# A change to a kernel

A Trainium2 kernel in raw Bass. Each change is traced through the code before it is run; then its result is given, and at the end why.

## The inputs

From the reference program:

~~~python
D_MODEL = 1024
BATCH = 1
SEQ = 256
DEPTH = 2
N_HEADS = 8
N_KV_HEADS = 2
HEAD_DIM = 64
ATTN_WIDTH = N_HEADS * HEAD_DIM
KV_WIDTH = N_KV_HEADS * HEAD_DIM
WINDOW = 128
BLOCK = 128
ROPE_DIM = HEAD_DIM // 4
ROPE_THETA = 500000.0
CONV_WIDTH = D_MODEL - ATTN_WIDTH
CONV_K = 3
MIX_WIDTH = ATTN_WIDTH + CONV_WIDTH
IN_WIDTH = ATTN_WIDTH + 2 * KV_WIDTH + 3 * CONV_WIDTH
SPLITS = (ATTN_WIDTH, ATTN_WIDTH + KV_WIDTH, ATTN_WIDTH + 2 * KV_WIDTH,
          ATTN_WIDTH + 2 * KV_WIDTH + CONV_WIDTH, ATTN_WIDTH + 2 * KV_WIDTH + 2 * CONV_WIDTH)
N_EXPERT_GROUPS = 4
EXPERTS_PER_GROUP = 8
N_EXPERTS = N_EXPERT_GROUPS * EXPERTS_PER_GROUP
TOP_K = 2
D_EXPERT = 512
MOE_BLOCK = 256
EPS = 1e-6
NEG_INF = -1e30
HEAD_DIM_2 = 128
ATTN_WIDTH_2 = N_HEADS * HEAD_DIM_2
IDX_HEADS = 16
IDX_DIM = 64
TOPK_MAX = 256
Q_BLOCK = 128
D_RNN = 1408
RNN_BLOCKS = 16
RNN_BLOCK_DIM = D_RNN // RNN_BLOCKS
CONV_WIDTH_2 = 4
LRU_C = 8.0
ROPE_THETA_2 = 10000.0
NORM_EPS = 1e-6
def setup_inputs(seed=0):
    out = dict(first_inputs(seed))
    for name, value in second_inputs(seed + 1).items():
        if name != "x":
            out[name + "_2"] = value
    return out
def setup_inputs(seed=0):
    import zlib
    import numpy as np
    out = dict(_drawn_inputs(seed))
    spreads = {}
    factors = {'attn_sink': 8.0,
     'norm_conv_out': 3.192,
     'b_router_group': 6.436,
     'b_router_expert': 4.127,
     'norm_g_2': 2.76,
     'conv_b_2': 3.291,
     'b_rg_2': 8.0,
     'b_ig_2': 8.0,
     'final_g_2': 2.78}
    for name, (base, spread) in spreads.items():
        noise = np.random.default_rng([zlib.crc32(name.encode()), seed]).standard_normal(out[name].shape)
        drawn = base * np.exp(spread * noise) if base else spread * noise
        out[name] = __import__('jax').numpy.asarray(drawn.astype(out[name].dtype))
    for name, factor in factors.items():
        out[name] = (out[name] * factor).astype(out[name].dtype)
    return out
~~~

## The kernel

This version passes the check below. Parts that the changes do not touch are left out, as marked.

~~~python
from contextlib import ExitStack
import numpy as np
import concourse.bass as bass
from concourse import mybir
# ... lines 5 to 10 stand in the diff
P = 128
SEQ = 256
NT = SEQ // P
D = 1024
KD = D // P
# ... lines 16 to 19 left out
HEADS = 8
HD1 = 64
KVH = 2
QW = HEADS * HD1
KVW = KVH * HD1
CW = D - QW
ROT1 = 8
GROUPS = 4
PER_GROUP = 8
NE = GROUPS * PER_GROUP
DE = 512
FE = DE // P
SLOTS = 64
ROUNDS = SEQ // SLOTS
ROUTER_W = GROUPS + NE
HD2 = 128
IH = 16
ID = 64
TOPK = min(256, SEQ // 4)
RNN = 1408
# ... lines 40 to 49 left out
MB2 = MA2 + D
BETWEEN = 2 * DEPTH
SECOND = BETWEEN + 1
# ... lines 53 to 58 stand in the diff
SLOT_F = 4096
BANKS = 8
IDLE_START, IDLE_EXPERTS, IDLE_MIXER, IDLE_BETWEEN, IDLE_ROUTER, IDLE_PICKS = 16, 16, 4, 36, 22, 4
# ... lines 62 to 72 left out
NROPE1 = NT * (HEADS + KVH) * ROT1
# ... lines 74 to 76 left out
BESIDE_HEAD = [[("u", 1), ("gc", 2)], [("u", 2)], [("gc", 3)], [("u", 3), ("gb", 0)], [("gb", 1), ("gb", 2)], [("gb", 3)],
# ... lines 78 to 81 left out
    for layer in range(DEPTH):
# ... lines 83 to 97 left out
    for layer in range(DEPTH):
# ... lines 99 to 121 left out
class Steps:
# ... lines 123 to 127 left out
    def __call__(self, ins, sem=None):
        sem = sem or self.own
# ... lines 130 to 135 left out
    def settle(self):
        if self.last is not None:
            self.eng.wait_ge(*self.last)
def program(nc, x_in, cols_in, rows_in, rope1_in, gains_in, router_in, w_in, w_out, w_gate, w_up, w_down,
            positions, w_in2, w_lru, w_oa, w_or, w_o, out):
    with ExitStack() as ctx:
        def sem(name):
# ... lines 143 to 149 stand in the diff
        ident = ctx.enter_context(nc.sbuf_tensor("ident", [P, P], F32))
        ones = ctx.enter_context(nc.sbuf_tensor("ones", [P, P], F32))
        zeros = ctx.enter_context(nc.sbuf_tensor("zeros", [P, P], F32))
        before = ctx.enter_context(nc.sbuf_tensor("before", [P, P], F32))
        iota_i = ctx.enter_context(nc.sbuf_tensor("iota_i", [P, SLOTS], I32))
        iota_f = ctx.enter_context(nc.sbuf_tensor("iota_f", [P, SLOTS], F32))
        cols = ctx.enter_context(nc.sbuf_tensor("cols", [P, DEPTH, NCOLS], F32))
        rows = ctx.enter_context(nc.sbuf_tensor("rows", [P, DEPTH * (ROUTER_W + HEADS) + INV2], F32))
        gain = ctx.enter_context(nc.sbuf_tensor("gain", [P, D], F32))
        ang = ctx.enter_context(nc.sbuf_tensor("ang", [P, NT, INV2], F32))
        cos2 = ctx.enter_context(nc.sbuf_tensor("cos2", [P, NT, INV2], F32))
        sin2 = ctx.enter_context(nc.sbuf_tensor("sin2", [P, NT, INV2], F32))
        pos_i = ctx.enter_context(nc.sbuf_tensor("pos_i", [P, NT], I32))
        pos_f = ctx.enter_context(nc.sbuf_tensor("pos_f", [P, NT], F32))
        decay = ctx.enter_context(nc.sbuf_tensor("decay", [P, DEPTH, RT], F32))
        lam_t = ctx.enter_context(nc.sbuf_tensor("lam_t", [P, 4, DEPTH, RT], F32))
        power = ctx.enter_context(nc.sbuf_tensor("power", [P, 4], F32))
        stat = ctx.enter_context(nc.sbuf_tensor("stat", [P, 64], F32))
        small = ctx.enter_context(nc.sbuf_tensor("small", [P, 15, NT, NE], F32))
# ... lines 169 to 171 left out
        WORK = 18240
        with nc.sbuf_tensor("work", [P, WORK], F32) as work:
            pass
        top = {}
        def carve(phase, *shape):
            n = int(np.prod(shape))
            at = top.get(phase, 0)
            top[phase] = at + n
            assert top[phase] <= WORK, (phase, top[phase])
            v = work[:, at:at + n]
            if len(shape) == 2:
                v = v.rearrange("p (a b) -> p a b", a=shape[0])
            if len(shape) == 3:
                v = v.rearrange("p (a b c) -> p a b c", a=shape[0], b=shape[1])
            return v
        window = carve("keep1", NT, SEQ)
        cos1 = carve("keep1", NROPE1)
        sin1 = carve("keep1", NROPE1)
        w_router = carve("keep1", KD, ROUTER_W)
# ... lines 191 to 209 stand in the diff
        hid = carve("moe", DE)
        hidT = carve("moe", FE * P)
# ... lines 212 to 223 stand in the diff
            return xg[:, half * KD // 2:(half + 1) * KD // 2].rearrange("p a b -> p (a b)")
        xr = carve("b2", RT, SEQ + TAPS2 - 1)
        top["b2"] += -top["b2"] % 8
        at_xc = top["b2"]
        xc = carve("b2", RT, SEQ)
        ra = carve("b2", RT, SEQ)
        at_ui = top["b2"]
        ui = carve("b2", RT, SEQ)
        qT = carve("b2", HEADS, SEQ)
        at_kT = top["b2"]
        kT = carve("b2", HEADS, SEQ)
        roped_at = top["b2"]
        roped = carve("b2", 4, 512)
        bias2 = carve("b2", 3 * P)
        iw = carve("b2", NT, IH)
        top["idx"] = roped_at
        carve("idx", 2, 512)
        wk = carve("idx", 2, 3 * P)
        top["att"] = 0
        s2 = carve("att", 2, 3 * P)
        pT2 = carve("att", 2, 3 * P)
        assert top["att"] <= RT * (SEQ + 3)
        tanh_a = xr.rearrange("p a b -> p (a b)")[:, 0:RT * SEQ].rearrange("p (a b) -> p a b", a=RT)
        merged = xc.rearrange("p a b -> p (a b)")[:, 0:KD * SEQ].rearrange("p (a b) -> p a b", a=KD)
        ra_words, ui_words = (z.rearrange("p a b -> p (a b)") for z in (ra, ui))
        iqT = ra_words[:, 0:IH // 2 * SEQ].rearrange("p (a b) -> p a b", a=IH // 2)
        ga_all = iqT
# ... lines 251 to 269 stand in the diff
        stream = ctx.enter_context(nc.sbuf_tensor("stream", [P, KD, 2, SEQ], F32R))
        hT_hi, hT_lo = stream[:, :, 0], stream[:, :, 1]
        w_hi = ctx.enter_context(nc.sbuf_tensor("w_hi", [P, CHUNKS, 512], F32R))
        w_lo = ctx.enter_context(nc.sbuf_tensor("w_lo", [P, CHUNKS, 512], F32R))
        banks = [ctx.enter_context(nc.psum_tensor(f"bank{b}", [P, 512], F32)) for b in range(BANKS)]
# ... lines 275 to 293 left out
        conv_sq = sem("conv_sq")
# ... lines 295 to 303 left out
        tables2_ready = sem("tables2_ready")
        lam_in = sem("lam_in")
        lam_exp = sem("lam_exp")
# ... lines 307 to 315 stand in the diff
        hT_lo_ready = sem("hT_lo_ready")
        chunk_hi = sem("chunk_hi")
        chunk_lo = sem("chunk_lo")
# ... lines 319 to 341 left out
        def hT_part(j):
            return hT[:, 4 * (j % 2):4 * (j % 2) + 4, j // 2 * P:(j // 2 + 1) * P]
        def uses(name):
            return TILE[name] // BANKS + 1
        def full(eng, name):
            eng.wait_ge(psum_full[TILE[name] % BANKS], uses(name))
        def emptied(eng, name):
            eng.wait_ge(psum_read[TILE[name] % BANKS], uses(name))
        def col(layer, name, k, rows_=slice(0, P)):
            a, n = COLS[name]
            return cols[rows_, layer, a + k:a + k + 1]
# ... lines 353 to 363 stand in the diff
                     + [("in", XR2, 512), ("in", XR2 + 512, 512), ("in", XR2 + 1024, 384)]
                     + [("in", V2, 512), ("in", V2 + 512, 512)]
                     + [("lru", 0, NBP * P), ("lru", 1, NBP * P)]
                     + [("in", GR2, 512), ("in", GR2 + 512, 512), ("in", GR2 + 1024, 384)]
                     + [("in", GA2, 512), ("in", GA2 + 512, 512)]
                     + [(kind, c0 + c, 256) for c in range(0, D, 256) for kind, c0 in (("in", MB2), ("or", 0))]
                     + [(kind, c0 + c, 256) for c in range(0, D, 256) for kind, c0 in (("in", MA2), ("oa", 0))]
# ... lines 371 to 377 left out
        def piece(slot, k, n):
            if slot < RING2:
                words = ring[:, slot, 0:k * n]
            elif slot < RING:
                words = ring_tail[:, slot - RING2, 0:k * n]
            else:
                words = extra[:, slot - RING, 0:k * n]
            return words.rearrange("p (k n) -> p k n", k=k)
        def arrive2(eng, layer, j):
            at = layer * NB2 + j
            kind, _, n = B2_PIECES[j]
            eng.wait_ge(w_loaded["b2"][at % RING2], 16 * (at // RING2 + 1))
# ... lines 390 to 395 left out
        SPLIT = ([(PROPE + c // 2, ("rope", c + 1), KD * 512) for c in range(2, 12, 2)]
# ... lines 397 to 410 left out
        MARKED0 = [sum(chunks_of(z) - (SPLIT[z][1] is not None) for z in range(q)) for q in range(len(SPLIT) + 1)]
        def chunk(layer, q, c):
            return layer * CHUNK0[-1] + CHUNK0[q] + c
        def chunk_left(eng, g):
# ... lines 415 to 417 left out
            if tile is not None and c == chunks_of(q) - 1:
                full(eng, (tile[0], layer, tile[1]))
# ... lines 420 to 426 left out
        PER_BANK = MOE_TILES // MOE_BANKS
        PER_PAIR = 6
        TURN = 4 * PER_PAIR
# ... lines 430 to 435 stand in the diff
        block = ctx.enter_context(nc.Block())
        @block.sync
        def _(sp):
            for t in range(NT):
                sp.dma_start(x[:, t], x_in[t * P:(t + 1) * P]).then_inc(x_loaded[t], 16)
# ... lines 441 to 447 stand in the diff
                    slot = mixer_piece(j)
                    if j == RING:
                        full(sp, ("q", layer, 1))
                    elif layer > 0:
                        left_by_experts(layer - 1, slot)
                    src = (w_in if kind == "in" else w_out)[layer].rearrange("(k p) n -> p k n", p=P)
                    if j == 0:
                        ks = slice(0, KD // 2)
# ... lines 456 to 463 stand in the diff
                    dst = piece(slot, FE, D)
                else:
                    src = (w_gate if idx % 2 == 0 else w_up)[layer].rearrange("e (p k) n -> e p k n", p=P)
# ... lines 467 to 482 stand in the diff
                    g = ((i + 1) % GROUPS) * PER_GROUP
                    for n in range(TURN):
# ... lines 485 to 491 stand in the diff
                mixer(layer)
                last_turn = experts(layer)
            for layer in range(DEPTH):
                for j, (kind, c0, n) in enumerate(B2_PIECES):
                    at = layer * NB2 + j
                    slot = at % RING2
                    if at < RING2:
                        left_by_experts(DEPTH - 1, slot)
                    else:
                        nm, last = B2_LAST[(at - RING2) % NB2]
                        full(sp, (nm, (at - RING2) // NB2, last))
                    if kind == "lru":
                        dst, src = ring[:, slot, 0:n], w_lru[layer, c0]
                    elif kind == "or":
                        dst = piece(slot, RT, n)
                        src = w_or[layer].rearrange("(k p) n -> p k n", p=P)[:, :, c0:c0 + n]
                    else:
                        w = {"in": w_in2, "oa": w_oa, "o": w_o}[kind]
                        dst = piece(slot, KD, n)
                        src = w[layer].rearrange("(k p) n -> p k n", p=P)[:, :, c0:c0 + n]
                    sp.dma_start(dst, src).then_inc(w_loaded["b2"][slot], 16)
            for t in range(NT):
                sp.wait_ge(h_ready, NT * FINAL + t + 1)
                sp.dma_start(out[t * P:(t + 1) * P], h[:, t]).then_inc(out_stored, 16)
            sp.wait_ge(out_stored, 16 * NT)
        @block.gpsimd
        def _(pool):
# ... lines 519 to 587 left out
        def _(act):
# ... lines 589 to 595 left out
            def copy_hT(stage, *tiles):
                for j in tiles:
                    full(act, ("hT", stage, j))
                    act.copy(hT_part(j), bank(("hT", stage, j))[:].rearrange("p (a b) -> p a b", b=P)
                             ).then_inc(psum_read[TILE[("hT", stage, j)] % BANKS], 1)
# ... lines 601 to 613 left out
            for layer in range(DEPTH):
                if layer > 0:
                    for t in range(NT):
                        act.wait_ge(moe[layer - 1]["x_ready"], t + 1)
# ... lines 618 to 634 left out
                gate_tile("gc", 0)
                gate_tile("gc", 1)
# ... lines 637 to 640 left out
                def exponentials(hh):
                    act.wait_ge(negmax, layer * HEADS + hh + 1)
# ... lines 643 to 653 left out
                for hh in range(HEADS):
# ... lines 655 to 665 left out
                    if hh % 2 == 1:
                        j = hh // 2
                        full(act, ("Y1", layer, j))
# ... lines 669 to 671 left out
                emptied(act, ("out1", layer, 5))
                square(2 * layer + 1, 0)
                copy_hT(2 * layer + 1, 0, 1)
                emptied(act, ("out1", layer, 7))
# ... lines 676 to 678 left out
                act.activation(small[:, 3, :, 0:GROUPS], small[:, 2, :, 0:GROUPS], ACT.Exp).then_inc(route_exp_out, 1)
                act.wait_ge(route_exp_in, 2 * layer + 2)
                act.activation(stat[:, 40:42], stat[:, 38:40], ACT.Exp).then_inc(route_exp_out, 1)
                load_gain(2 * layer + 2)
                if layer == DEPTH - 1:
# ... lines 684 to 690 stand in the diff
                        act.wait_ge(M[f"read{4 + m % 4}"], i * PER_BANK + (m // 4 + 1))
                    def m_bank(m):
                        return banks[4 + m % 4]
                    for p in range(4):
                        m0 = PAIR_TILES * p
# ... lines 696 to 701 stand in the diff
                            m_full(m)
                            act.activation(hid[up, :].rearrange("s (f p) -> s f p", f=FE),
                                           m_bank(m)[gate, :].rearrange("s (p f) -> s f p", f=FE), ACT.Silu
                                           ).then_inc(M["silu"], 1)
                        m = m0 + T_HID
                        m_full(m)
                        act.copy(hidT, m_bank(m)[:]).then_inc(M[f"read{4 + m % 4}"], 1)
                        m_emptied(m0 + T_COMB)
                        for hf in range(2):
                            m = m0 + T_OUT + hf
# ... lines 712 to 722 stand in the diff
            for layer in range(DEPTH):
                stage = SECOND + layer
                for t in range(NT):
                    if layer == 0:
                        act.wait_ge(h_ready, NT * BETWEEN + t + 1)
                    else:
                        emptied(act, ("out2", layer - 1, 2 + t))
# ... lines 730 to 732 left out
                for j in range(4):
                    emptied(act, ("hT", stage, j))
                act.copy(hT_hi, hT[:]).then_inc(hT_hi_ready, 1)
                def round_weights(q, k0, k1):
                    w = arrive2(act, layer, SPLIT[q][0])
                    for k in range(k0, k1):
# ... lines 739 to 741 left out
                        act.copy(w_hi[:, g % CHUNKS, 0:w.shape[2]], w[:, k]).then_inc(chunk_hi, 1)
# ... lines 743 to 765 left out
                for q in (QXR, QXR + 1, QXR + 2):
                    round_weights(q + 1, 0, CHUNKS)
                    for j in range(4 * (q - QXR), min(4 * (q - QXR) + 4, RT)):
                        full(act, ("xr", layer, j))
                        act.copy(xr[:, j, TAPS2 - 1:], bank(("xr", layer, j))[:, 0:SEQ]).then_inc(xr_half, 1)
# ... lines 771 to 817 left out
                def exponentials2(hh):
                    act.wait_ge(negmax2, layer * HEADS + hh + 1)
# ... lines 820 to 835 left out
                def round_words(q, c0=0, c1=None):
                    words = arrived_words(act, layer, SPLIT[q][0])
                    for c in range(c0, chunks_of(q) if c1 is None else c1):
# ... lines 839 to 841 left out
                        act.copy(w_hi[:, g % CHUNKS, 0:src.shape[1]], src).then_inc(chunk_hi, 1)
                def round_merged(k):
                    act.wait_ge(merged_ready, KD * layer + k + 1)
                    act.copy(act_hi[:, k], merged[:, k]).then_inc(merged_hi, 1)
                round_words(QPAIR)
                act.wait_ge(rnn_gated, RT * (layer + 1))
                act.copy(act_hi[:], ui[:, 0:KD]).then_inc(ui_hi_ready, 1)
                act.copy(ui_hi_rest[:], ui[:, KD:]).then_inc(ui_hi_ready, 1)
# ... lines 850 to 854 left out
                for pair in range(PAIRS):
                    nm, j0 = ("mb", 2 * pair) if pair < 4 else ("ma", 2 * pair - 8)
# ... lines 857 to 863 left out
                    if pair == 0:
                        for half in range(2):
                            act.wait_ge(attn_gated, 2 * layer + half + 1)
                            act.copy(gated[:, 0, 4 * half:4 * half + 4], qT[:, 4 * half:4 * half + 4]).then_inc(gated_hi, 1)
# ... lines 868 to 879 left out
        def _(dve):
# ... lines 881 to 959 left out
            def first_mixer(layer):
# ... lines 961 to 1009 left out
                def weights(hh):
                    st = stat[:, 16 + 8 * (hh % 2):24 + 8 * (hh % 2)]
                    dve.wait_ge(exps, layer * HEADS + hh + 1)
# ... lines 1013 to 1034 left out
                for i in range(8):
                    hf, t, part = OUT1[i]
# ... lines 1037 to 1056 left out
            def router(layer):
# ... lines 1058 to 1065 left out
                idx = iota_f[:, 0:NE]
# ... lines 1067 to 1133 left out
            def turns(layer):
                S.settle()
                for r in range(1, ROUNDS):
                    S(dve.tensor_scalar(stat[:, 50 + r:51 + r], stat[:, 50:51], float(SLOTS * r), float(GROUPS),
# ... lines 1138 to 1140 left out
                S.settle()
                S(dve.tensor_scalar(trips_i[:, 1:2], stat[:, 54:55], float(GROUPS - 1), None, ALU.add))
                S(dve.tensor_scalar(trips_i[:, 0:1], stat[:, 54:55], float(GROUPS), None, ALU.add), trips_ready)
# ... lines 1144 to 1151 stand in the diff
                                            slots[:, t].unsqueeze(2).to_broadcast([P, 2, SLOTS]), ALU.is_equal),
                          M["picked"] if t == NT - 1 else None)
                    T.settle()
# ... lines 1155 to 1167 stand in the diff
                        dve.wait_ge(M[f"full{4 + m % 4}"], i * PER_BANK + (m // 4 + 1))
                    def m_bank(m):
                        return banks[4 + m % 4]
                    for p in range(4):
                        m0 = PAIR_TILES * p
# ... lines 1173 to 1178 stand in the diff
                            dve.wait_ge(M["silu"], i * 8 + (2 * p + side + 1))
                            act_h = hid[up, :].rearrange("s (f p) -> s f p", f=FE)
                            dve.tensor_tensor(act_h, act_h, m_bank(m)[up, :].rearrange("s (p f) -> s f p", f=FE), ALU.mult
                                              ).then_inc(M[f"read{4 + m % 4}"], 1)
                        e_next = cur + 2 * (p + 1) if p < 3 else nxt
                        picks(T, (p + 1) % 2, e_next)
                        gates_of_pair(T, (p + 1) % 2, e_next)
                        m = m0 + T_COMB
                        m_full(m)
                        dve.tensor_copy(comb[:, p % 2], m_bank(m)[:, 0:SEQ])
                        dve.tensor_copy(slot_gate[0:64], m_bank(m)[0:64, SEQ:SEQ + 1])
                        T.marks(dve.tensor_copy(slot_gate[64:P], m_bank(m)[64:P, SEQ + 1:SEQ + 2]),
                                M[f"read{4 + m % 4}"], i * PER_BANK + (m // 4 + 1))
                        for hf in range(2):
                            m = m0 + T_OUT + hf
                            cs = slice(hf * 512, (hf + 1) * 512)
                            dve.wait_ge(M["y_hi"], i * 8 + (2 * p + hf + 1))
                            T.settle()
# ... lines 1197 to 1206 stand in the diff
                        xs = x[:, t, hf * 512:(hf + 1) * 512]
                        S(dve.tensor_tensor(xs, banks[2 * t + hf][:], xs, ALU.add), M["x_ready"] if hf else None)
                for t in range(NT):
                    normalise(2 * layer + 2, t, h if layer + 1 < DEPTH else x)
            def second(layer):
# ... lines 1212 to 1218 left out
                dve.tensor_tensor(hT_lo, hT[:], hT_hi, ALU.subtract).then_inc(hT_lo_ready, 1)
                for c in range(14):
                    name = ("rope", layer, c)
                    t = c % 2
                    full(dve, name)
                    if c >= 4:
                        full(dve, ("ropeT", layer, c - 4))
                    half = HD2 // 2 if c < 8 else ID // 2
# ... lines 1227 to 1315 left out
                for part, js in enumerate((slice(0, 5), slice(5, 8), slice(8, RT))):
# ... lines 1317 to 1321 left out
                    dve.wait_ge(kept_ready, 3 * layer + part + 1)
# ... lines 1323 to 1358 left out
                def weights(hh):
                    st = stat[:, 16 + 8 * (hh % 2):24 + 8 * (hh % 2)]
                    b = hh % 2
                    dve.wait_ge(exps2, layer * HEADS + hh + 1)
# ... lines 1363 to 1379 left out
                def rest_of_merged(k):
                    dve.wait_ge(merged_hi, KD * layer + k + 1)
                    dve.tensor_tensor(merged_lo_t[:, k], merged[:, k], act_hi[:, k], ALU.subtract).then_inc(merged_lo, 1)
# ... lines 1383 to 1393 left out
                for part, (ks, hi) in enumerate(((slice(0, KD), act_hi[:]), (slice(KD, RT), ui_hi_rest[:]))):
                    dve.wait_ge(ui_hi_ready, 2 * layer + part + 1)
                    dve.tensor_tensor(ui_lo[:, ks], ui[:, ks], hi, ALU.subtract).then_inc(ui_lo_ready, 1)
                rest_of_words(QPAIR + 1)
                S.settle()
                for half in range(2):
                    dve.wait_ge(silu_ga, 2 * layer + half + 1)
# ... lines 1401 to 1403 left out
                for pair in range(PAIRS):
                    nm, j0 = ("mb", 2 * pair) if pair < 4 else ("ma", 2 * pair - 8)
# ... lines 1406 to 1418 left out
                    if pair == 0:
                        for half in range(2):
                            hs = slice(4 * half, 4 * half + 4)
                            dve.wait_ge(gated_hi, 2 * layer + half + 1)
                            dve.tensor_tensor(gated[:, 1, hs], qT[:, hs], gated[:, 0, hs], ALU.subtract).then_inc(gated_lo, 1)
# ... lines 1424 to 1455 left out
        def _(pe):
# ... lines 1457 to 1465 left out
            def turn_h(stage, t, idle=0):
                if idle > 0:
                    after_experts = stage == SECOND or (stage > 0 and stage % 2 == 0)
                    keep_clock(next(("hT", stage, j) for j in range(2 * t, 4)
                                    if not after_experts or TILE[("hT", stage, j)] % BANKS >= MOE_BANKS), idle)
                pe.wait_ge(h_ready, NT * stage + t + 1)
                for j in (2 * t, 2 * t + 1):
                    name = ("hT", stage, j)
# ... lines 1474 to 1478 left out
                for j in (2 * t, 2 * t + 1):
                    emptied(pe, ("hT", stage, j))
            def by_token(name, w, n, t):
                claim(name)
                for k in range(KD):
                    mm = pe.matmul(bank(name)[:, 0:n], hT[:, k, t * P:(t + 1) * P], w[:, k, 0:n],
                                   start=(k == 0), stop=(k == KD - 1))
                done(mm, name)
            def by_feature(dst, w, f, rhs=None, nk=KD):
                rhs = hT if rhs is None else rhs
# ... lines 1489 to 1500 stand in the diff
                seg = f"mix{layer}"
                def arrive(j):
                    pe.wait_ge(w_loaded[seg][mixer_piece(j)], mixer_count(j))
                    return piece(mixer_piece(j), KD, MIX_PIECES[j][2])
# ... lines 1505 to 1510 left out
                else:
# ... lines 1512 to 1514 left out
                    slot = mixer_piece(0)
                    w = piece(slot, KD, QW)
# ... lines 1517 to 1535 left out
                gate_tile("gc", 0)
                gate_tile("gc", 1)
# ... lines 1538 to 1549 left out
                def scores(hh):
# ... lines 1551 to 1553 left out
                    kk = kT1[r, 0 if hh % 2 == hh // 4 else 1]
# ... lines 1555 to 1558 left out
                def mixer_out(i):
                    hf, t, part = OUT1[i]
# ... lines 1561 to 1569 left out
                for hh in range(HEADS):
# ... lines 1571 to 1574 left out
                    pe.wait_ge(probs, layer * HEADS + hh + 1)
# ... lines 1576 to 1580 left out
                    for nm, j in BESIDE_HEAD[hh]:
                        if nm == "out1":
                            pe.wait_ge(conv_sq, 4 * layer + 4)
# ... lines 1584 to 1646 left out
                M = moe[layer]
                seg = f"moe{layer}"
# ... lines 1649 to 1655 left out
                for _ in range(IDLE_PICKS):
                    pe.matmul(banks[free_bank][:, 0:P], zeros[:], ones[:], start=True, stop=True)
                emptied(pe, ("rank", layer, 0))
                def turn(i, first):
                    def m_claim(m):
                        if m >= MOE_BANKS or not first:
                            pe.wait_ge(M[f"read{4 + m % 4}"], i * PER_BANK + m // 4)
                    def m_emptied(m):
                        pe.wait_ge(M[f"read{4 + m % 4}"], i * PER_BANK + (m // 4 + 1))
                    def m_bank(m):
                        return banks[4 + m % 4]
                    def m_done(mm, m):
# ... lines 1668 to 1675 stand in the diff
                        m_emptied(PAIR_TILES * p + T_OUT + 1)
                        for t in range(NT):
                            for hf in range(2):
                                for part in (y_hi, y_lo):
                                    mm = pe.matmul(banks[2 * t + hf][:], comb[:, p % 2, t * P:(t + 1) * P],
                                                   part[:, hf * 512:(hf + 1) * 512],
                                                   start=(first and p == 0 and part is y_hi), stop=True,
                                                   skip_group_check=True)
                        return mm
                    for p in range(4):
# ... lines 1686 to 1695 stand in the diff
                            wg, wu = weights_in(p, 2 * side), weights_in(p, 2 * side + 1)
                            m_claim(m)
                            for k in range(KD):
                                if side == 0 and k % (KD // 2) == 0:
                                    m_emptied(m0 + T_XG + k // (KD // 2))
                                lhs = xg[:, k, side * SLOTS:(side + 1) * SLOTS]
                                pe.matmul(m_bank(m)[gate, :], lhs, wg[:, k], start=(k == 0), stop=(k == KD - 1),
                                          skip_group_check=True)
                                mu = pe.matmul(m_bank(m)[up, :], lhs, wu[:, k], start=(k == 0), stop=(k == KD - 1),
                                               skip_group_check=True)
                            m_done(mu, m)
                        if p > 0 or not first:
# ... lines 1708 to 1712 left out
                        for f in range(FE):
                            mm = pe.transpose(m_bank(m)[:, f * P:(f + 1) * P], hid[:, f * P:(f + 1) * P], ident[:])
# ... lines 1715 to 1717 left out
                        pe.wait_ge(M["gated"], i * 4 + (p + 1))
# ... lines 1719 to 1743 left out
                for b in range(MOE_BANKS, BANKS):
                    pe.wait_ge(M[f"read{b}"], (more + 1) * PER_BANK)
# ... lines 1746 to 1751 left out
                mm.then_inc(M["scattered"], 1)
            for layer in range(DEPTH):
# ... lines 1754 to 1795 left out
                def split_pair(pair, hi, lo, val_ready):
                    nm, j0 = ("mb", 2 * pair) if pair < 4 else ("ma", 2 * pair - 8)
# ... lines 1798 to 1822 left out
                def split_product(q, ready=None, x_hi=hT_hi, x_lo=hT_lo):
                    nm, last = SPLIT[q][1]
# ... lines 1825 to 1909 left out
                for hh in range(HEADS):
# ... lines 1911 to 1914 left out
                    pe.wait_ge(probs2, layer * HEADS + hh + 1)
# ... lines 1916 to 1938 left out
def _block_diagonal(w):
    whole = np.zeros((RNN, RNN), w.dtype)
# ... lines 1941 to 1981 left out
~~~

## The check

Each version is built for the chip and then run in the instruction-level simulator with its race detector on. The run must end, and the outputs must be finite and agree with the reference within bounds. A version can fail by a data race, a semaphore race, a deadlock, NaN or inf, wrong values, a read of memory that it has not written, or a refusal by the build. The simulator fills memory that was never written with NaN and refuses most reads of bytes that still belong to an earlier tile. The race detector takes semaphore waits and drains, with what follows from them, as order. Queue order serves between TensorE's matmuls and transposes, except in the row-tile case below; on another engine it does not order a compute instruction's write after an earlier compute instruction's read, whatever the distance. It also counts as data races, when nothing orders them, two engines on one PSUM bank and 32-partition quadrant, reads included; two matmuls from different row tiles of one tiling mode into one bank and quadrant; and two Pool instructions in which different Q7 cores both read or both write the same 16 partitions, the cores being counted from each operand's start partition. A wait on an engine's compute instruction covers its earlier compute instructions. Most reads of SBUF or PSUM bytes last written under another tensor's name are refused, padding included.

## Change 1, to the kernel above

~~~diff
--- before.py
+++ after.py
@@ -5,6 +5,7 @@
 F32 = mybir.dt.float32
 F32R = mybir.dt.float32r
 I32 = mybir.dt.int32
+BF16 = mybir.dt.bfloat16
 ALU = mybir.AluOpType
 ACT = mybir.ActivationFunctionType
 AX = mybir.AxisListType
@@ -53,6 +54,7 @@
 FINAL = SECOND + DEPTH
 FFN_STAGES = [2 * _layer + 1 for _layer in range(DEPTH)]
 RING = 6
+BESIDE = 1
 RING2 = 4
 CHUNKS = 4
 EXTRA = 2
@@ -143,7 +145,9 @@
             return ctx.enter_context(nc.semaphore(name))
         ring = ctx.enter_context(nc.sbuf_tensor("ring", [P, RING2, SLOT_F], F32))
         x = ctx.enter_context(nc.sbuf_tensor("x", [P, NT, D], F32))
-        h = ctx.enter_context(nc.sbuf_tensor("h", [P, NT, D], F32))
+        with nc.sbuf_tensor("h", [P, NT, D], F32) as h:
+            pass
+        h_others = ctx.enter_context(nc.sbuf_tensor("h_others", [P, 2, NT, D], BF16))
         with nc.sbuf_tensor("hT", [P, KD, SEQ], F32) as hT:
             pass
         act_hi = ctx.enter_context(nc.sbuf_tensor("act_hi", [P, KD, SEQ], F32R))
@@ -191,19 +195,22 @@
         router_gain = carve("keep1", KD)
         top["mix1"] = top["moe"] = top["keep1"]
         qkv = carve("mix1", NT, QW + 2 * KVW)
-        kswap = carve("mix1", NT, KVW)
-        rt1 = carve("mix1", 4, NROPE1)
-        qT1 = carve("mix1", HEADS // 2, SEQ)
-        kT1 = carve("mix1", 2, SEQ)
-        gb = carve("mix1", 4, SEQ)
-        gc = carve("mix1", 4, SEQ)
-        cu = carve("mix1", 4, SEQ + 2)
-        yc = carve("mix1", 4, SEQ)
-        yc_t = carve("mix1", SEQ)
         yT = carve("mix1", KD, SEQ)
         sq = carve("mix1", KD, SEQ)
         s1 = carve("mix1", 2, NT, SEQ)
         pT1 = carve("mix1", 2, NT, SEQ)
+        qT1 = carve("mix1", HEADS // 2, SEQ)
+        kT1 = carve("mix1", 2, SEQ)
+        assert top["mix1"] >= WORK - 2 * SLOT_F
+        yc = carve("mix1", 4, SEQ)
+        yc_t = carve("mix1", SEQ)
+        cu = carve("mix1", 4, SEQ + 2)
+        gb = carve("mix1", 4, SEQ)
+        kswap = carve("mix1", NT, KVW)
+        assert top["mix1"] <= WORK - SLOT_F
+        top["mix1"] = WORK - SLOT_F
+        gc = carve("mix1", 4, SEQ)
+        rt1 = carve("mix1", 4, NROPE1)
         xg = carve("moe", KD, 2 * SLOTS)
         pick = carve("moe", 2, NT, 2 * SLOTS)
         pair_gates = carve("moe", 2, NT, 2)
@@ -212,12 +219,17 @@
         top["moe"] += -top["moe"] % 8
         at_comb = top["moe"]
         carve("moe", 2, SEQ)
+        at_parts = top["moe"]
+        carve("moe", NT, D // 2)
+        at_pick_b = top["moe"]
+        carve("moe", 2, NT, SLOTS)
+        h_rest = hT[:].rearrange("p a b -> p (a b)").rearrange("p (a b) -> p a b", a=NT)
         slot_gate = stat[:, 56:57]
         slot_number = small[:, 13].rearrange("p a b -> p (a b)")
         y = act_hi[:].rearrange("p a b -> p (a b)").rearrange("p (a b) -> p a b", a=2)
         y_hi, y_lo = y[:, 0], y[:, 1]
-        extra = work[:, WORK - EXTRA * SLOT_F:].rearrange("p (a b) -> p a b", a=EXTRA)
-        assert top["moe"] <= WORK - EXTRA * SLOT_F
+        extra = work[:, WORK - (EXTRA + BESIDE) * SLOT_F:].rearrange("p (a b) -> p a b", a=EXTRA + BESIDE)
+        assert top["moe"] <= WORK - (EXTRA + BESIDE) * SLOT_F
         gain_second = work[:, 0:D]
         assert top["keep1"] >= D
         def gathered(half):
@@ -251,19 +263,21 @@
         ikT = ra_words[:, IH // 2 * SEQ:(IH // 2 + 1) * SEQ]
         ropetmp = ui_words[:, 0:1024].rearrange("p (a b) -> p a b", a=2)
         vv = h
-        def over_work(*parts):
+        def over_work(*parts, kind=F32R):
             got, over = [], 0
             with ExitStack() as once:
                 for name, at, *shape in parts:
                     if at > over:
                         once.enter_context(nc.sbuf_tensor(f"below_{name}", [P, at - over], F32))
-                    got.append(once.enter_context(nc.sbuf_tensor(name, [P, *shape], F32R)))
-                    over = at + int(np.prod(shape))
+                    got.append(once.enter_context(nc.sbuf_tensor(name, [P, *shape], kind)))
+                    over = at + int(np.prod(shape)) * (2 if kind == BF16 else 4) // 4
             return got
         ui_hi_rest, merged_lo_t, ui_lo, gated = over_work(("ui_hi_rest", 6 * SEQ, RT - KD, SEQ),
                                                           ("merged_lo_t", at_xc, KD, SEQ), ("ui_lo", at_ui, RT, SEQ),
                                                           ("gated", at_kT, 2, HEADS, SEQ))
         comb, = over_work(("comb", at_comb, 2, SEQ))
+        h_first, pick_b = over_work(("h_first", at_parts, NT, D), ("pick_b", at_pick_b, 2, NT, 2 * SLOTS), kind=BF16)
+        h_thirds = (h_first, h_others[:, 0], h_others[:, 1])
         ctx.enter_context(nc.sbuf_tensor("under_work", [P, WORK], F32))
         with nc.sbuf_tensor("ring_tail", [P, RING - RING2, SLOT_F], F32) as ring_tail:
             pass
@@ -307,9 +321,10 @@
         decay_ready = sem("decay_ready")
         out_stored = sem("out_stored")
         SEGS = ["mix0", "moe0", "mix1", "moe1", "b2"]
-        w_loaded = {s: [sem(f"w_loaded_{s}_{k}") for k in range(RING + EXTRA)] for s in SEGS}
+        PLACES = {"mix": RING, "moe": RING + EXTRA + BESIDE, "b2": RING2}
+        w_loaded = {s: [sem(f"w_loaded_{s}_{k}") for k in range(PLACES[s.rstrip("01")])] for s in SEGS}
         moe = [{n: sem(f"moe{l}_{n}") for n in ["picked", "gated", "full4", "full5", "full6", "full7", "read4", "read5", "read6",
-                                                "read7", "silu", "y_hi", "scattered", "dve", "x_ready"]}
+                                                "read7", "silu", "y_hi", "scattered", "dve", "x_ready", "part1", "rest1", "part2", "parts"]}
                for l in range(DEPTH)]
         roped2 = sem("roped2")
         hT_hi_ready = sem("hT_hi_ready")
@@ -353,11 +368,12 @@
         SINK0 = DEPTH * ROUTER_W
         INV0 = SINK0 + DEPTH * HEADS
         def mixer_piece(j):
-            return (j + RING - 1) % RING
+            return (4, 0, 1, 2, 3, 5, 4)[j]
         def mixer_count(j):
             return 32 if j == RING else 16
         MIX_PIECES = [("in", 0, QW), ("in", QW, 2 * KVW), ("in", QW + 2 * KVW + CW, CW),
                       ("in", QW + 2 * KVW + 2 * CW, CW), ("in", QW + 2 * KVW, CW), ("out", 0, 512), ("out", 512, 512)]
+        HELD = [1, 2, 3, 4, 6, 5]
         MIX_LAST = [("q", 1), ("kv", 1), ("gc", 3), ("u", 3), ("gb", 3), ("out1", 3), ("out1", 7)]
         B2_PIECES = ([("in", Q2, 512), ("in", Q2 + 512, 512), ("in", K2, 512), ("in", K2 + 512, 512)]
                      + [("in", IQ2, 512), ("in", IQ2 + 512, 512), ("in", IK2, 128)]
@@ -430,6 +446,12 @@
         MOE_RING = RING + EXTRA
         ROUND_TRIPS = TURN // MOE_RING
         assert TURN % MOE_RING == 0
+        def moe_slot(n, first):
+            if first and n <= MOE_RING:
+                return n
+            return (n - 1) % MOE_RING
+        def moe_arrivals(n, first):
+            return 1 if first and n == 0 else (n - 1) // MOE_RING + 1
         def piece_last(n):
             pair, idx = n // PER_PAIR, n % PER_PAIR
             return PAIR_TILES * pair + (T_GU, T_GU, T_GU + 1, T_GU + 1, T_OUT + 1, T_OUT + 1)[idx]
@@ -441,7 +463,7 @@
             for dst, src in ((rows[:], rows_in), (cols[:], cols_in), (pos_i[:], positions)):
                 sp.dma_start(dst, src).then_inc(consts_loaded, 16)
             def left_by_experts(layer, slot):
-                m = piece_last(TURN - MOE_RING + slot)
+                m = piece_last(TURN - MOE_RING + 1 + slot)
                 sp.wait_ge(moe[layer][f"full{4 + m % 4}"], last_turn * PER_BANK + (m // 4 + 1))
             def mixer(layer):
                 for j, (kind, c0, n) in enumerate(MIX_PIECES):
@@ -456,8 +478,8 @@
                         sp.dma_start(piece(slot, KD, n)[:, ks], src[:, ks, c0:c0 + n]).then_inc(q_first_half, 16)
                     ks = slice(KD // 2 if j == 0 else 0, KD)
                     sp.dma_start(piece(slot, KD, n)[:, ks], src[:, ks, c0:c0 + n]).then_inc(w_loaded[f"mix{layer}"][slot], 16)
-            def expert_piece(layer, e0, n):
-                p, idx, slot = n // PER_PAIR, n % PER_PAIR, n % MOE_RING
+            def expert_piece(layer, e0, n, first):
+                p, idx, slot = n // PER_PAIR, n % PER_PAIR, moe_slot(n, first)
                 e = e0 + (2 * p + (idx % 2 if idx >= 4 else idx // 2))
                 if idx >= 4:
                     src = w_down[layer].rearrange("e (p k) n -> e p k n", p=P)
@@ -467,16 +489,20 @@
                     dst = piece(slot, KD, DE)
                 sp.dma_start(dst, src[e]).then_inc(w_loaded[f"moe{layer}"][slot], 16)
             def experts(layer):
-                for n in range(TURN):
+                for n in (0, 1, 2, MOE_RING, 3, MOE_RING - 1, 5, 4, 6, *range(MOE_RING + 1, TURN)):
                     if n < RING:
-                        nm, last_tile = MIX_LAST[n + 1]
+                        nm, last_tile = MIX_LAST[HELD[n]]
                         full(sp, (nm, layer, last_tile))
-                    elif n < MOE_RING:
+                    elif n == MOE_RING:
+                        emptied(sp, ("u", layer, 3))
+                    elif n == MOE_RING - 1:
+                        sp.wait_ge(conv_sq, 4 * (layer + 1))
+                    elif n == MOE_RING - 2:
                         emptied(sp, ("out1", layer, 7))
                     else:
-                        m = piece_last(n - MOE_RING)
+                        m = piece_last(n - MOE_RING - (1 if n <= 2 * MOE_RING else 0))
                         sp.wait_ge(moe[layer][f"full{4 + m % 4}"], m // 4 + 1)
-                    expert_piece(layer, 0, n)
+                    expert_piece(layer, 0, n, True)
                 sp.wait_ge(trips_ready, layer + 1)
                 last = sp.value_load(trips_i[0:1, 1:2], min_val=GROUPS - 1, max_val=GROUPS * ROUNDS - 1)
                 with sp.Fori(0, last) as i:
@@ -485,7 +511,7 @@
                         m = piece_last((n - MOE_RING) % TURN)
                         sp.wait_ge(moe[layer][f"full{4 + m % 4}"],
                                    i * PER_BANK + (m // 4 + 1 + (PER_BANK if n >= MOE_RING else 0)))
-                        expert_piece(layer, g, n)
+                        expert_piece(layer, g, n, False)
                 return last
             last_turn = None
             for layer in range(DEPTH):
@@ -684,7 +710,7 @@
                     full(act, ("rank", layer, 0))
                     act.dma_start(gain_second, gains_in[SECOND]).then_inc(gain_second_loaded, 16)
                 M = moe[layer]
-                def turn(i):
+                def turn(i, first):
                     def m_full(m):
                         act.wait_ge(M[f"full{4 + m % 4}"], i * PER_BANK + (m // 4 + 1))
                     def m_emptied(m):
@@ -696,6 +722,12 @@
                         m = m0 + T_XG
                         m_full(m)
                         act.copy(gathered(0), m_bank(m)[:]).then_inc(M[f"read{4 + m % 4}"], 1)
+                        if first and p == 0:
+                            for t in range(NT):
+                                act.copy(h_thirds[0][:, t], h[:, t]).then_inc(M["part1"], 1)
+                            for t in range(NT):
+                                act.wait_ge(M["rest1"], NT)
+                                act.copy(h_thirds[1][:, t], h_rest[:, t]).then_inc(M["part2"], 1)
                         for side in range(2):
                             m = m0 + T_GU + side
                             up, gate = (slice(0, 64), slice(64, P)) if side == 0 else (slice(64, P), slice(0, 64))
@@ -712,11 +744,11 @@
                             m_full(m)
                             act.activation(y_hi[:, hf * 512:(hf + 1) * 512], m_bank(m)[:], ACT.Copy, scale=slot_gate
                                            ).then_inc(M["y_hi"], 1)
-                turn(0)
+                turn(0, True)
                 act.wait_ge(trips_ready, layer + 1)
                 more = act.value_load(trips_i[0:1, 1:2], min_val=GROUPS - 1, max_val=GROUPS * ROUNDS - 1)
                 with act.Fori(0, more) as j:
-                    turn(j + 1)
+                    turn(j + 1, False)
             for t in range(NT):
                 act.wait_ge(moe[DEPTH - 1]["x_ready"], t + 1)
                 square(BETWEEN, t)
@@ -1144,8 +1176,13 @@
                 S.settle()
             def experts(layer):
                 M = moe[layer]
-                def picks(T, b, e0):
+                def picks(T, b, e0, whole=False):
                     slots = small[:, 14, :, bass.ds(e0, 2)]
+                    if not whole:
+                        for t in range(NT):
+                            dve.tensor_tensor(pick_b[:, b, t].rearrange("p (a b) -> p a b", a=2),
+                                              slot_number.unsqueeze(1).to_broadcast([P, 2, SLOTS]),
+                                              slots[:, t].unsqueeze(2).to_broadcast([P, 2, SLOTS]), ALU.is_equal)
                     for t in range(NT):
                         T(dve.tensor_tensor(pick[:, b, t].rearrange("p (a b) -> p a b", a=2),
                                             slot_number.unsqueeze(1).to_broadcast([P, 2, SLOTS]),
@@ -1155,13 +1192,13 @@
                     T(dve.tensor_scalar(slots, slots, -float(SLOTS), None, ALU.add))
                 def gates_of_pair(T, b, e0):
                     T(dve.tensor_copy(pair_gates[:, b], small[:, 12, :, bass.ds(e0, 2)]), M["gated"])
-                picks(S, 0, 0)
+                picks(S, 0, 0, whole=True)
                 gates(layer)
                 S.settle()
                 gates_of_pair(S, 0, 0)
                 turns(layer)
                 STEPS = 2 * 4
-                def turn(i, cur, nxt):
+                def turn(i, cur, nxt, first):
                     T = Steps(dve, M["dve"], {M["dve"].name: i * STEPS, M["picked"].name: i * 4 + 1,
                                               M["gated"].name: i * 4 + 1})
                     def m_full(m):
@@ -1173,6 +1210,15 @@
                         m = m0 + T_XG + 1
                         m_full(m)
                         dve.tensor_copy(gathered(1), m_bank(m)[:]).then_inc(M[f"read{4 + m % 4}"], 1)
+                        if first and p == 0:
+                            for t in range(NT):
+                                dve.wait_ge(M["part1"], t + 1)
+                                dve.tensor_tensor(h_rest[:, t], h[:, t], h_thirds[0][:, t], ALU.subtract
+                                                  ).then_inc(M["rest1"], 1)
+                            for t in range(NT):
+                                dve.wait_ge(M["part2"], t + 1)
+                                dve.tensor_tensor(h_thirds[2][:, t], h_rest[:, t], h_thirds[1][:, t], ALU.subtract
+                                                  ).then_inc(M["parts"], 1)
                         for side in range(2):
                             m = m0 + T_GU + side
                             up = slice(0, 64) if side == 0 else slice(64, P)
@@ -1197,10 +1243,10 @@
                             dve.scalar_tensor_tensor(out=y_lo[:, cs], in0=m_bank(m)[:], scalar=slot_gate, in1=y_hi[:, cs],
                                                      op0=ALU.mult, op1=ALU.subtract).then_inc(M[f"read{4 + m % 4}"], 1)
                     assert T.n[M["dve"].name] == STEPS
-                turn(0, 0, PER_GROUP)
+                turn(0, 0, PER_GROUP, True)
                 more = dve.value_load(trips_i[0:1, 1:2], min_val=GROUPS - 1, max_val=GROUPS * ROUNDS - 1)
                 with dve.Fori(0, more) as j:
-                    turn(j + 1, ((j + 1) % GROUPS) * PER_GROUP, ((j + 2) % GROUPS) * PER_GROUP)
+                    turn(j + 1, ((j + 1) % GROUPS) * PER_GROUP, ((j + 2) % GROUPS) * PER_GROUP, False)
                 dve.wait_ge(M["scattered"], 1)
                 for t in range(NT):
                     for hf in range(2):
@@ -1489,12 +1535,13 @@
                 for k in range(nk):
                     mm = pe.matmul(dst, w[:, k, f * P:(f + 1) * P], rhs[:, k], start=(k == 0), stop=(k == nk - 1))
                 return mm
-            def gather(dst, half, b):
+            def gather(dst, half, b, parts, wanted):
                 for kk in range(KD // 2):
                     k = half * KD // 2 + kk
                     for t in range(NT):
-                        mm = pe.matmul(dst[:, kk * P:(kk + 1) * P], h[:, t, k * P:(k + 1) * P], pick[:, b, t],
-                                       start=(t == 0), stop=(t == NT - 1))
+                        for part in parts:
+                            mm = pe.matmul(dst[:, kk * P:(kk + 1) * P], part[:, t, k * P:(k + 1) * P], wanted[:, b, t],
+                                           start=(t == 0 and part is parts[0]), stop=(t == NT - 1 and part is parts[-1]))
                 return mm
             pe.wait_ge(masks_ready, 1)
             for layer in range(DEPTH):
@@ -1668,8 +1715,9 @@
                         mm.then_inc(M[f"full{4 + m % 4}"], 1)
                     def weights_in(p, idx):
                         n = PER_PAIR * p + idx
-                        pe.wait_ge(w_loaded[seg][n % MOE_RING], (i * ROUND_TRIPS + (n // MOE_RING + 1)) * 16)
-                        return piece(n % MOE_RING, *((KD, DE) if idx < 4 else (FE, D)))
+                        slot = moe_slot(n, first)
+                        pe.wait_ge(w_loaded[seg][slot], (i * ROUND_TRIPS + moe_arrivals(n, first)) * 16)
+                        return piece(slot, *((KD, DE) if idx < 4 else (FE, D)))
                     def scatter(p):
                         m_emptied(PAIR_TILES * p + T_COMB)
                         m_emptied(PAIR_TILES * p + T_OUT)
@@ -1686,10 +1734,13 @@
                         b = p % 2
                         m0 = PAIR_TILES * p
                         pe.wait_ge(M["picked"], i * 4 + (p + 1))
+                        whole = first and p == 0
+                        if first and p == 1:
+                            pe.wait_ge(M["parts"], NT)
                         for half in range(2):
                             m = m0 + T_XG + half
                             m_claim(m)
-                            m_done(gather(m_bank(m), half, b), m)
+                            m_done(gather(m_bank(m), half, b, (h,) if whole else h_thirds, pick if whole else pick_b), m)
                         for side in range(2):
                             m = m0 + T_GU + side
                             up, gate = (slice(0, 64), slice(64, P)) if side == 0 else (slice(64, P), slice(0, 64))
~~~

### Trace

**Step 1. Hunks in order.**
- BF16, `BESIDE = 1`.
- `h` becomes a released allocation; `h_others` takes its place.
- `mix1` carves are reordered. `moe` gains bytes for `h_first` and `pick_b`. `h_rest` views `hT`. `extra` has three slots.
- `over_work` takes a dtype. `w_loaded` is sized per segment, and four semaphores are added per layer.
- `mixer_piece` is permuted; `HELD`, `moe_slot` and `moe_arrivals` are new.
- SP's `left_by_experts`, `expert_piece` and first-turn order and waits change.
- ACT and DVE split `h` in three in the first pair.
- `picks` also writes `pick_b`; `gather` takes parts; PE waits `parts`.

**Step 2. Space.** `h` is 2·1024·4 = 8192 bytes and `h_others` 2·2·1024·2 = 8192, so the total is unchanged. `keep1` is 512+160+160+288+8 = 1128 words. `moe` runs: xg 2152, pick 2664, pair_gates 2672, hid and hidT 3696 (a multiple of 8), comb 4208, parts 5232, pick_b 5488. The limit is 18240−12288 = 5952, so the assert holds. `h_first` has 2048 bf16 = 1024 words and `pick_b` 512 bf16 = 256 words, matching their carves. `over` becomes at_parts+1024, which equals at_pick_b, so no filler is needed.

**Step 3. `mix1` layout.** qkv 2664, yT 4712, sq 6760, s1 7784, pT1 8808, qT1 9832, kT1 10344; 10344 ≥ 10048 holds. Then yc 11368, yc_t 11624, cu 12656, gb 13680, kswap 13936 ≤ 14144. gc and rt1 follow from 14144 to 15808. Extra slot 6 is words 5952–10048, slot 7 is 10048–14144 and slot 8 is 14144–18240. The tail of kT1, 10048–10344, lies inside slot 7. That needs step 7.

**Step 4. Expert ring counts.** First turn: n=0..8 go to slots 0..8, n=9 to 0, n=16 to 7, n=17 to 0, n=23 to 6. PE's arrivals: n=8 wants 1 on slot 8; n=9 wants 8//8+1 = 2 on slot 0; n=17 wants 3; n=16 wants 2 on slot 7. All agree. Slot 7 ends the first turn at two arrivals. In turn 1, n=0 has slot (−1)%8 = 7 and wants 3+0 = 3; n=8 wants 4, n=16 wants 5. Turn 2, n=0 wants 6, which is 2+3+1. Slot 0 in turn 1 wants 4 at n=1, also right.

**Step 5. Reuse waits.** For n=9..16 the earlier holder is n−9, and from 17 on n−8, as the `1 if n <= 2 * MOE_RING` term says. In the loop n=0 replaces n=16 of the turn before, `(0-8)%24 = 16`. `left_by_experts` with slot 0 gives n=17 and with slot 5 gives n=22, the true last holders. Only slots 0..5 reach it, so index 24 never arises.

**Step 6. Mixer slots.** j maps to 4,0,1,2,3,5,4. j=6 reuses slot 4 after `("q",1)`, with count 32. `HELD` = 1,2,3,4,6,5 names the last user of slots 0..5: kv, gc, u, gb, out1 7, out1 3. Each matches. `PLACES` gives 6, 9 and 4 semaphores, enough for each segment. That is 34 where there were 40, with 8 new ones in `moe`: two more in all.

**Step 7. Early loads over mixer data.** n=8 waits `emptied(("u", layer, 3))`. gc 3 is scheduled at head 2 and u 3 at head 3, so a DVE product of u and gc would release gc, and rt1 is older. n=7 waits `conv_sq` at 4·(layer+1), then writes 10048–14144. Does any head still read kT1 then? `scores(hh)` reads kT1 through head 7. gb 3 is beside head 5, and conv_sq can come only after it. Whether the fourth conv_sq follows an engine's wait on scores(7) lies in lines 961–1034 and 643–671, which are left out. PE's own `conv_sq` wait before out1 does not settle it. This stays open: a possible race, not shown by printed lines.

**Step 8. cu's two pad columns.** cu was at 7144–8176, outside the experts' bytes; now layer 0's experts load over it. A per-layer memset makes this harmless, a single one at start would not. Those lines are left out too.

**Step 9. `h` overwritten by its own parts.** ACT writes `h_thirds[0]` from `h`, incrementing part1. DVE, already past full of T_XG+1, writes `h_rest` and increments rest1. ACT waits rest1 ≥ 2 before writing `h_others[:, 0]`, which covers the first 4096 bytes of `h`. By then both gather halves, both DVE reads and ACT's own reads are ordered. DVE waits part2 t+1 before writing `h_others[:, 1]`; part2 itself follows rest1 = 2, so its read of `h_rest` is ordered as well. PE waits `parts` ≥ 2 before pair 1, which covers ACT's writes through DVE.

**Step 10. `h_rest` against y.** `act_hi` shares hT's bytes. ACT writes y_hi in the same pair after full of T_OUT. DVE's products on `hid` follow its last read of `h_rest`. Lines 1708–1712, which should make the hid transpose wait on those products, are omitted; it must wait for them to transpose correct data. PE's earlier reads of hT precede the gather that DVE waited for. y is rewritten under its own name before PE reads it.

**Step 11. After the experts.** DVE waits `scattered` before `normalise` writes `h` again under its own name, so PE's bf16 reads are over. The last layer writes x instead, and `h` is filled by a later norm.

**Step 12. pick_b.** Pair 0 of turn 0 uses `pick` with fp32 `h`; its `picks(T, 1, ...)` writes pick_b half 1 for pair 1. `picked` sits on a later DVE instruction and so covers the bf16 ones. `T.settle()` precedes the decrement of slots, closing that write-after-read. PE's earlier use of the same half ended before full T_XG+1 of the following pair, which DVE waited for. `pick` is still written for comb.

**Step 13. Operands and values.** Both gather operands are bf16, or both fp32; accumulation is in fp32 PSUM. Start is set at t=0 on the first part only and stop at t=1 on the last. Three bf16 parts hold 24 bits, so the sum restores `h` to fp32 precision, and 0/1 picks are exact. Elementwise bf16 outputs are in SBUF, where the Trainium skill's 4-byte write rule for PSUM does not apply.

**Step 14. Progress.** ACT waits rest1, DVE waits part1 and full T_XG+1. PE reaches T_XG+1 without needing ACT's later copies, so there is no cycle. SP's order 0,1,2,8,3,7,5,4,6 follows mixer events that need no expert weights.

**Step 15. Weighing.** Ring arithmetic, aliasing and the split all close. The riskiest new access seen whole is the write of `h_others` over `h`, closed by `act.wait_ge(M["rest1"], NT)`. Two doubts rest on omitted lines: kT1's tail under slot 7 against `conv_sq`, which would be a data race, and cu's padding in layer 1. The printed lines show no certain fault, so a pass is forecast with a race as the main alternative.

Verdict before the run: it passes the check (chance of passing: 60 in 100).

### Result

The version failed with a data race.

~~~text
RaceCondition: Single-core race (core 0)
WRITE(work) without proper synchronization with prior op READ(work) which is PE instruction #224, but this WRITE is only synchronized with PE instructions through #222. The current op is SDMA packets on HWDGE queue of SP (qSPDynamicHW) engines 0,1,2,3,4,5,6,7,8,9,10,11,12,13,14,15 (#18 on engine 0).
Prior Instruction I-6592 :  PE Matmult out=[dt.float32@bank7_set+256:[[512, 128], [1, 256]]] in=[dt.float32@work_set+1177192:[[18240, 64], [1, 256]], dt.float32@work_set+1177064:[[18240, 64], [1, 128]]] start_tensor_calc=True stop_tensor_calc=True tile_size=(64, 128) tile_position=(64, 0)  update:S[psum_full_7]++1
Current Instruction I-77 :  SP DMACopy wait:S[conv_sq]>=4 out=[dt.float32@work_set+10048:[[18240, 128], [1, 4096]]] in=[dt.float32@w_up_dram_set+1048576:[[4096, 128], [1, 4096]]] queue=qSPDynamicHW mode=Copy oob_is_err=True cce_op=AluOpType.bypass single_packet=False ant_dge_precooked=True  update:S[w_loaded_moe0_7]+=16
~~~

## Trying a fix

Step 7 found this. In the message, #224 reads words 9832–10088 of `kT1` for head 7; the SP DMA writes from 10048, its `conv_sq` wait covering PE only through #222. SP must also wait for head 7's `probs`, which keeps the early load and layout.

~~~diff
--- before.py
+++ after.py
@@ -498,4 +498,5 @@
                     elif n == MOE_RING - 1:
                         sp.wait_ge(conv_sq, 4 * (layer + 1))
+                        sp.wait_ge(probs, HEADS * (layer + 1))
                     elif n == MOE_RING - 2:
                         emptied(sp, ("out1", layer, 7))
~~~

PE waits `probs` at `layer * HEADS + hh + 1`, so eight arrive per layer, and head 7's must follow both its score products, the last readers of `kT1`. The mixer needs no later load of SP, so no cycle arises. The space and the other counts stay. The main risk is step 10's and step 8's left-out lines: the padding of `cu` in layer 1 may be overwritten for good, giving wrong values. Chance of passing: 77 in 100.

The patched version passed the check.

The run bears out the cause and shows no second fault; the padding of `cu` gave none, and the patched version was not run on a chip. The patch cures the fault with a little more order than needed: "SP must also wait for head 7's `probs`" is too strong, since the score tile's completion would do. Where `probs` is raised lies in left-out lines. Given up is some overlap of that load with head 7's softmax. Placing `kT1` wholly below slot 7 would be another cure, provided that no other buffer that is still used after the wait on `conv_sq`, such as `qT1`, takes those words.

## Why change 1 failed

A load may land only after the last reader of each buffer under it, and the wait on `conv_sq` does not cover head 7's reads of `kT1`: by the message it covers PE only through #222. In the old kernel `kT1` ended at word 5096, below both extra slots, and those waited for `("out1", layer, 7)`.

A chip is exposed too: the Trainium skill's architecture overview calls unsynchronised concurrent access to the same memory a real hazard. Weights could replace keys before they are read.

The trace in hindsight. Step 3 found the exact place, and step 7 asked the right question and left it open. Step 15 listed the doubt, yet said "Ring arithmetic, aliasing and the split all close", which contradicts step 7, and forecast a pass.

The assumption was that an order existed unless shown otherwise. The printed code leaned the other way. The latest prerequisite of `conv_sq` that is printed, `("gb", 3)`, stands beside head 5, and no printed wait links the convolution to head 7's scores. The guard also replaced `emptied(sp, ("out1", layer, 7))` for these words. The assertion `top["mix1"] >= WORK - 2 * SLOT_F` bounds `yc` onwards from below and lets `kT1` run into the slot.

Step 8's doubt about `cu` is not borne out: the patched version keeps the same layout and passed the check.

To carry over. When scratch buffers are repacked under a DMA landing area and its wait is moved earlier, list every buffer overlapping the area to the word, and require the waits before the load to cover each one's last use. A wait on one stream of work covers a buffer read by another only as far as other waits, drains or queue order link the two.
